# A change to a kernel

A Trainium2 kernel in Tile. Each change is traced through the code before it is run; then its result is given, and at the end why.

## The inputs

From the reference program:

~~~python
D_MODEL = 1024
BATCH = 1
SEQ = 512
DEPTH = 1
N_META = 16
ATT_HEADS = 4
ATT_HEAD_DIM = 64
ATT_V_DIM = 2 * ATT_HEAD_DIM
REC_HEADS = 4
REC_DK = 128
REC_DV = 128
ATT_WIDTH = ATT_HEADS * ATT_V_DIM
REC_WIDTH = REC_HEADS * REC_DV
MIX_WIDTH = ATT_WIDTH + REC_WIDTH
COL_SIZES = (
    ATT_HEADS * 2 * ATT_HEAD_DIM,
    ATT_HEADS * 2 * ATT_HEAD_DIM,
    ATT_WIDTH,
    REC_HEADS * REC_DK,
    REC_HEADS * REC_DK,
    REC_WIDTH,
    REC_WIDTH,
)
IN_COLS = sum(COL_SIZES)
SPLIT_POINTS = tuple(int(v) for v in np.cumsum(COL_SIZES)[:-1])
Q_BLOCK = 128
REC_CHUNK = 64
ROPE_THETA = 10000.0
PEER_HEADS = 8
PEER_QUERY_DIM = 256
N_KEYS = 128
N_EXPERTS = N_KEYS * N_KEYS
PEER_TOPK = 16
PEER_BLOCK = 128
EPS = 1e-6
DEPTH_2 = 4
N_MIXERS = 3
EXPAND = 2
D_INNER = EXPAND * D_MODEL
POOL_WINDOWS = (2, 4, 8, 16)
N_POOL_GROUPS = len(POOL_WINDOWS)
POOL_GROUP = D_INNER // N_POOL_GROUPS
CONV_WIDTH = 3
N_HEADS = 16
QK_NOPE_DIM = 128
QK_ROPE_DIM = 64
Q_LORA_RANK = 384
def setup_inputs(seed=0):
    out = dict(first_inputs(seed))
    for name, value in second_inputs(seed + 1).items():
        if name != "x":
            out[name + "_2"] = value
    return out
def setup_inputs(seed=0):
    import zlib
    import numpy as np
    out = dict(_drawn_inputs(seed))
    spreads = {}
    factors = {'diff_lambda_k2': 4.173,
     'pool_norm_2': 2.777,
     'pool_scale_2': 3.941,
     'conv_norm_2': 2.79,
     'mla_norm_2': 8.0,
     'mla_q_norm_2': 8.0,
     'mla_kv_norm_2': 8.0,
     'final_norm_2': 2.795}
    for name, (base, spread) in spreads.items():
        noise = np.random.default_rng([zlib.crc32(name.encode()), seed]).standard_normal(out[name].shape)
        drawn = base * np.exp(spread * noise) if base else spread * noise
        out[name] = __import__('jax').numpy.asarray(drawn.astype(out[name].dtype))
    for name, factor in factors.items():
        out[name] = (out[name] * factor).astype(out[name].dtype)
    return out
~~~

## The kernel

This version passes the check below. Parts that the changes do not touch are left out, as marked.

~~~python
import math
from contextlib import ExitStack
import numpy as np
import concourse.bass as bass
import concourse.tile as tile
from concourse import mybir
from concourse._compat import with_exitstack
F32 = mybir.dt.float32
F32R = mybir.dt.float32r
F16 = mybir.dt.float16
U32 = mybir.dt.uint32
U16 = mybir.dt.uint16
I32 = mybir.dt.int32
AF = mybir.ActivationFunctionType
OP = mybir.AluOpType
AX = mybir.AxisListType
PSUM = bass.MemoryType.PSUM
DRAM = bass.MemoryType.DRAM
NM = 16
S = 512
T = NM + S
D = 1024
KT = D // 128
H1 = 4
HD = 64
NH2 = 16
EPS = 1e-6
LAM_INIT = 0.8 - 0.6 * math.exp(-0.3 * 0)
ATT_SCALE2 = (128 + 64) ** -0.5
NEG = -1e30
GSCALE = 2.0 ** 14
MAGIC = 12582912.0
SHIFT = 18.0
# ... lines 34 to 45 stand in the diff
for _name, _w in (("cos", T), ("sin", T), ("perm", 128), ("causal", 128), ("lev", 8 * 128),
                  ("invcnt", 64), ("invf", 1)):
    _c[_name] = (_n, _w)
    _n += _w
CST_COLS = _n
_v = {}
_n = 0
for _name, _w in (("mix", 8), ("ffn", 8), ("fin", 8), ("pool0", 8), ("pool1", 8), ("conv", 8),
                  ("mla", 8), ("fin2", 8), ("ps0", 16), ("ps1", 16), ("cw", 48), ("qn", 3),
                  ("kvn", 2), ("lb", 8), ("recn", 4), ("subln", 1), ("lam", 4)):
# ... lines 56 to 67 stand in the diff
               stop=None):
    nc = tc.nc
    vector, scalar, gpsimd, tensor, sync = nc.vector, nc.scalar, nc.gpsimd, nc.tensor, nc.sync
    cp = ctx.enter_context(tc.tile_pool(name="cp", bufs=1))
    hp = ctx.enter_context(tc.tile_pool(name="hp", bufs=1))
    wp = ctx.enter_context(tc.tile_pool(name="wp", bufs=4))
    xp = ctx.enter_context(tc.tile_pool(name="xp", bufs=KT))
    np_ = ctx.enter_context(tc.tile_pool(name="np", bufs=1))
    pm = ctx.enter_context(tc.tile_pool(name="pm", bufs=8, space=PSUM))
    cs = cp.tile([128, CST_COLS - 2 * T - 8 * 128], F32, name="cs")
    vc = cp.tile([128, VEC_COLS], F32, name="vc")
    c0 = _c["perm"][0]
    def ccol(name):
        o, w = _c[name]
        if o > _c["lev"][0]:
            o -= 8 * 128
        return cs[:, o - c0:o - c0 + w]
    def vcol(name, i=0, n=1):
        o, w = _v[name]
        return vc[:, o + i:o + i + n]
    H = hp.tile([128, KT, T], F32, name="H")
    scalar.dma_start(vc, vec)
    l0 = _c["lev"][0]
    h = [H[:, kt, NM:] for kt in range(KT)]
    ident = cp.tile([128, 128], F32, name="ident")
    gpsimd.memset(ident, 1.0)
    gpsimd.affine_select(ident, ident, pattern=[[-1, 128]], base=0, channel_multiplier=1,
                         compare_op=OP.is_equal, fill=0.0)
# ... lines 96 to 99 left out
    mshift = cp.tile([128, 1], F32, name="mshift")
    gpsimd.memset(mshift, -SHIFT)
    def load_x():
        for kt in range(KT):
            sync.dma_start(H[:, kt], xT[kt])
# ... lines 105 to 107 left out
    def ptile():
        return pm.tile([128, 512], F32, name="mm")
    def load_w(src, n=1024, pool=None, bufs=None):
        pool = pool or wp
        raw = wp.tile([128, 1024], F32, name="wraw", bufs=3)
        sync.dma_start(raw[:, :n], src)
        hi = pool.tile([128, 1024], F32R, name="whi", bufs=bufs)
        scalar.copy(hi[:, :n], raw[:, :n])
        lo = pool.tile([128, 1024], F32R, name="wlo", bufs=bufs)
        vector.tensor_sub(lo[:, :n], raw[:, :n], hi[:, :n].bitcast(F32))
        return hi, lo
    def mm3(ps, sh, sl, mh, ml, start, stop):
        tensor.matmul(ps, sh, mh, start=start, stop=False)
        tensor.matmul(ps, sh, ml, start=False, stop=False)
        tensor.matmul(ps, sl, mh, start=False, stop=stop)
    def mm_steps(ps, w, off, x, stride=128):
        hi, lo = w
        us = 3 * x[0][0].shape[1] / 2400.0
        for k, (xh, xl) in enumerate(x):
            o = off + k * stride
            mm3(ps, hi[:, o:o + 128], lo[:, o:o + 128], xh, xl, k == 0, k == len(x) - 1)
            yield us
    def mm_tile(*args, **kw):
        for _ in mm_steps(*args, **kw):
            pass
    def rstd(ss, n, scale):
        p = ss.shape[0]
        t = np_.tile([128, 32], F32, name="rs_t", bufs=2)
        vector.tensor_scalar(t[:p, :n], ss, scale, EPS, op0=OP.mult, op1=OP.add)
        r = np_.tile([128, 32], F32, name="rs_r", bufs=3)
        gpsimd.tensor_tensor(r[:p, :n], t[:p, :n], mhalf[:p, :n], op=OP.pow)
        return r
    def bcast_cols(ps, r, c, n=4, off=0):
        for t in range(n):
            tensor.matmul(ps[:, off + t * 128:off + (t + 1) * 128],
                          r[:, c + t:c + t + 1].to_broadcast([128, 128]), ident, start=True, stop=True)
    def sumsq(tiles, scales=None, two=False):
        acc = None
        n = tiles[0].shape[1]
        for i, t in enumerate(tiles):
            sq = np_.tile([128, T], F32, name="sq", bufs=2)
            scalar.activation(sq[:, :n], t, AF.Square, scale=scales[:, i:i + 1] if scales is not None else 1.0)
            if two and i == len(tiles) - 1:
                return acc, sq
            if acc is None:
                acc = sq
            else:
                a2 = np_.tile([128, T], F32, name="acc", bufs=2)
                gpsimd.tensor_tensor(a2[:, :n], acc[:, :n], sq[:, :n], op=OP.add)
                acc = a2
        return acc
    def norm_r(acc, width):
        ss = ptile()
        parts = acc if isinstance(acc, tuple) else (acc,)
        for t in range(4):
            for p in parts:
                tensor.matmul(ss[:, t:t + 1], p[:, t * 128:(t + 1) * 128], ones[:, 0:1], start=p is parts[0],
                              stop=p is parts[-1])
        return rstd(ss[:, 0:4], 4, 1.0 / width)
    def spread(r):
        pb = ptile()
        bcast_cols(pb, r, 0)
        rb = np_.tile([128, T], F32, name="rb", bufs=2)
        scalar.copy(rb[:, :512], pb)
        return rb[:, :512]
    def split(x32, n=512, tagp="x", pool=None, bufs=None):
        pool = pool or xp
        hi = pool.tile([128, T if tagp == "x" else n], F32R, name=tagp + "h", bufs=bufs)
        lo = pool.tile([128, T if tagp == "x" else n], F32R, name=tagp + "l", bufs=bufs)
        scalar.copy(hi[:, :n], x32)
        vector.tensor_sub(lo[:, :n], x32, hi[:, :n].bitcast(F32))
        return hi[:, :n], lo[:, :n]
    def split_scaled(src, wc, n=512):
# ... lines 181 to 186 left out
        for dp in range(4):
# ... lines 188 to 193 left out
        for _ in out_steps(wsrc, parts):
            pass
    def puller(feed):
        turn = [0]
# ... lines 198 to 218 left out
    def token_mix():
        with tc.tile_pool(name="b1", bufs=1, reuse_waits="tile") as bp:
            def at(name="a"):
                return bp.tile([128, T], F32, name="a", bufs=20)
            pre = {16: load_w(w_in[16])}
# ... lines 224 to 226 left out
            acc = sumsq([H[:, kt] for kt in range(KT)])
# ... lines 228 to 267 left out
            rb = bp.tile([128, T], F32, name="rb1")
# ... lines 269 to 307 left out
            def proj_tok(i, v):
                ws = [load_w(w_tok[i, k2]) for k2 in range(4)]
# ... lines 310 to 321 left out
            def rec_mm(hd):
                pf = yield from proj_all(16 + hd)
                pq = yield from proj_real(12 + hd)
# ... lines 325 to 341 left out
            def rec_head(hd, kf, f, q):
# ... lines 343 to 345 left out
                tiles = [slice(NM + j * 128, NM + (j + 1) * 128) for j in range(4)]
# ... lines 347 to 357 left out
                while b < 512:
# ... lines 359 to 387 left out
                    tp = tv.rearrange("p (n two) -> p n two", two=2)
# ... lines 389 to 426 left out
            def att_proj(hd):
                kT, qT = at(), at()
# ... lines 429 to 432 left out
            def att_scores(kT, qT, i):
# ... lines 434 to 436 left out
                for p in range(2):
                    rows = slice(p * 64, (p + 1) * 64)
# ... lines 439 to 453 left out
                    scalar.activation(s[:, :nk], s[:, :nk], AF.Sigmoid, bias=cf[:, p:p + 1],
                                      scale=rq8[:, i:i + 1], accum_out=cf[:, 4 + p:5 + p])
# ... lines 456 to 460 left out
                vector.scalar_tensor_tensor(w[:, :nk], pr[0][:, :nk], cf[:, 6:7], pr[1][:, :nk],
                                            op0=OP.mult, op1=OP.add)
                return w
            def att_head(hd, kT, qT):
                po = None
                ws = {0: att_scores(kT, qT, 0)}
                yield
                for i in range(4):
                    nk = NM + (i + 1) * 128
                    if i < 3:
                        ws[i + 1] = att_scores(kT, qT, i + 1)
                        yield
                    w = ws.pop(i)
                    pt = ptile()
                    for j in range(i + 1):
                        tensor.transpose(pt[:, j * 128:(j + 1) * 128], w[:, NM + j * 128:NM + (j + 1) * 128], ident)
                    pt2 = ptile()
                    tensor.transpose(pt2[:NM, :128], w[:, :NM], ident)
                    wT = at()
                    scalar.copy(wT[:, :nk - NM], pt[:, :nk - NM])
                    wm = bp.tile([NM, 128], F32, name="wm", bufs=2)
                    scalar.copy(wm, pt2[:NM, :128])
                    yield
                    while 0 not in have:
                        yield
                    po = po or ptile()
                    vs = slice(hd * 128, (hd + 1) * 128)
                    qs = slice(i * 128, (i + 1) * 128)
# ... lines 489 to 492 left out
                yield from head_norm(hd, po, subw)
            heads = [None] * 8
            rgs = [None] * 4
            def head_norm(i, po, wc):
                o = at()
                scalar.copy(o[:, :512], po)
                sq = at()
                gpsimd.tensor_tensor(sq[:, :512], o[:, :512], o[:, :512], op=OP.mult)
                yield
                ss = ptile()
                for t in range(4):
                    tensor.matmul(ss[:, t:t + 1], sq[:, t * 128:(t + 1) * 128], ones[:, 0:1], start=True, stop=True)
# ... lines 505 to 511 left out
            def gate_proj(hd):
                sg = at()
                ps = yield from proj_real(24 + hd)
                silu_to(sg[:, :512], ps, rb[:, NM:])
                rgs[hd] = sg
            vr = bp.tile([128, 5, 512], F32, name="vt", bufs=2)
            va = bp.tile([128, 5, 512], F32, name="vt", bufs=2)
            live, ready, late, have = [], [], [], set()
            def base():
                def throttle():
                    while len(ready) > 1:
# ... lines 523 to 532 left out
                for hd in (2, 3):
                    yield from throttle()
                    p0 = yield from rec_mm(hd)
                    rec_start(hd, *p0)
                    yield from throttle()
                    yield from att_proj(hd - 1)
                yield from throttle()
                yield from att_proj(3)
                for hd in range(4):
                    yield from gate_proj(hd)
                while None in heads[4:]:
                    yield None
                parts = []
                for hd in range(4):
                    o = heads[4 + hd]
                    vector.tensor_tensor(o[:, :512], o[:, :512], rgs[hd][:, :512], op=OP.mult)
                    parts.append(split(o[:, :512]))
                yield from out_steps(w_out[1], parts)
            feed = [base()]
            pull = puller(feed)
            while feed or live or ready:
                while ready and len(live) < 3:
                    live.append(ready.pop(0))
                    pull(START)
                if not live:
                    pull(1.0)
                for g in list(live):
                    if next(g, live) is live:
                        live.remove(g)
                    pull(FILL1)
            accumulate_out(w_out[0], [split(o[:, :512]) for o in heads[:4]])
# ... lines 564 to 570 stand in the diff
                srcs += [u_t[e] for e in range(gr * 8, gr * 8 + 8) if e >= EARLY]
                srcs += [v_t[gr * 4 + q2, half] for half in range(2) for q2 in range(4)]
            ws = []
            def ahead():
                while srcs and len(ws) <= AHEAD:
                    ws.append(load_w(srcs.pop(0)))
            def next_w():
# ... lines 578 to 599 stand in the diff
        def list_scores(c, q):
            ps = ptile()
# ... lines 602 to 666 stand in the diff
                rep = bp.tile([128, 128], F32, name="rep", bufs=2)
                vector.max(tv[:, hd, 0:8], cand[:, hd])
                vector.max_index(tp[:, hd, 0:8], tv[:, hd, 0:8], cand[:, hd])
# ... lines 670 to 750 stand in the diff
            mm_tile(ps[:, :ND], next_w(), 0, xn)
            if e % 2 == 0:
                hid[0] = bp.tile([128, 2, ND], F32, name="hid", bufs=2)
# ... lines 754 to 857 stand in the diff
        parts = []
        for n, gr in enumerate(order):
            if gr * 8 >= EARLY:
                parts = []
                for q in range(8):
                    ps = ptile()
                    mm_tile(ps[:, :ND], next_w(), 0, xn)
                    a = np_.tile([128, T], F32, name="acc", bufs=2)
                    scalar.activation(a[:, :ND], ps[:, :ND], AF.Gelu)
                    parts += weighted([a[:, :ND]], g, q)
                    slot()
            coming = []
            nxt = order[n + 1] if n < 15 else None
            if n < 15:
                g = get_gates(nxt)
            for half in range(2):
                acc = [ptile() for _ in range(4)]
                for q2 in range(4):
                    if half and nxt is not None and nxt * 8 < EARLY:
                        hh = bp.tile([128, 2, ND], F32, name="hh", bufs=2)
                        sync.dma_start(hh, hid_d[nxt * 4 + q2])
                        w = next_w()
                        coming += weighted([hh[:, q] for q in range(2)], g, q2 * 2)
                    else:
                        w = next_w()
                    for q in range(2):
                        mh, ml = parts[q2 * 2 + q]
                        for dt in range(4):
                            sl = slice(q * 512 + dt * 128, q * 512 + (dt + 1) * 128)
                            mm3(acc[dt][:, :ND], w[0][:, sl], w[1][:, sl], mh, ml, q2 + q == 0, q2 * 2 + q == 7)
                    slot()
                for dt in range(4):
# ... lines 890 to 897 stand in the diff
        for kt in range(KT):
            vector.scalar_tensor_tensor(h[kt], h[kt], vcol("fin2", kt), rb, op0=OP.mult, op1=OP.mult)
    def pool_layer(L):
        with tc.tile_pool(name="pl", bufs=1, reuse_waits="tile") as bp:
            pre = [load_w(pw_in[L, c]) for c in range(2)]
            if L == 0:
                w12 = bp.tile([128, KT], F32, name="w12")
                vector.tensor_tensor(w12, vcol("fin", 0, KT), vcol("pool0", 0, KT), op=OP.mult)
            else:
                w12 = vcol("pool1", 0, KT)
            xw = [split_scaled(h[kt], w12[:, kt:kt + 1]) for kt in range(KT)]
            rb = None
            if L == 0:
                acc0 = sumsq(h)
                acc1 = bp.tile([128, 512], F32, name="acc1")
                vector.tensor_copy(acc1, acc0[:, :512])
                acc = sumsq(h, vcol("fin", 0, KT))
            else:
                acc = sumsq(h)
            def first_norm():
                ss = ptile()
                for t in range(4):
                    ts_ = slice(t * 128, (t + 1) * 128)
                    tensor.matmul(ss[:, t:t + 1], acc1[:, ts_], ones[:, 0:1], start=True, stop=True)
                    tensor.matmul(ss[:, 4 + t:5 + t], acc[:, ts_], ones[:, 0:1], start=True, stop=True)
                sc = bp.tile([128, 16], F32, name="sc")
                r1 = rstd(ss[:, 0:4], 4, 1.0 / D)
                vector.tensor_tensor(sc[:, 0:4], r1[:, 0:4], r1[:, 0:4], op=OP.mult)
                vector.tensor_tensor(sc[:, 4:8], sc[:, 0:4], ss[:, 4:8], op=OP.mult)
                r2 = rstd(sc[:, 4:8], 4, 1.0 / D)
                vector.tensor_tensor(sc[:, 8:12], r1[:, 0:4], r2[:, 0:4], op=OP.mult)
                return sc[:, 8:12], r1
            def first_apply(r1):
                rb1 = spread(r1)
                for kt in range(KT):
                    vector.scalar_tensor_tensor(h[kt], h[kt], vcol("fin", kt), rb1, op0=OP.mult, op1=OP.mult)
            def u_mm(g, c):
                wt = pre.pop(0) if pre else load_w(pw_in[L, g * 4 + c])
                ps = ptile()
                mm_tile(ps, wt, 0, xw)
                return ps
            def u_pool(g, ps):
                w = WINDOWS[g]
                u = bp.tile([128, T], F32, name="u", bufs=4)
                gpsimd.memset(u[:, :NM], 0.0)
                vector.tensor_tensor(u[:, NM:], ps, rb, op=OP.mult)
                s, k = u, 1
                while k < w:
                    s2 = bp.tile([128, T], F32, name="s", bufs=3)
                    lo = 2 * k - 1
                    vector.tensor_tensor(s2[:, lo:], s[:, lo:], s[:, lo - k:T - k], op=OP.add)
                    s, k = s2, 2 * k
                p = bp.tile([128, 512], F32, name="p", bufs=2)
                vector.scalar_tensor_tensor(p, s[:, NM:], 1.0 / w, u[:, NM:], op0=OP.mult, op1=OP.subtract)
                f = bp.tile([128, 16], F32, name="f", bufs=2)
                vector.tensor_tensor(f[:, :w], s[:, NM:NM + w], ccol("invcnt")[:, g * 16:g * 16 + w], op=OP.mult)
                vector.tensor_tensor(p[:, :w], f[:, :w], u[:, NM:NM + w], op=OP.subtract)
                return split(p, tagp="pp", pool=bp, bufs=6)
            def z_mm(g, c):
                wt = load_w(pw_in[L, 16 + g * 4 + c])
                ps = ptile()
                mm_tile(ps, wt, 0, xw)
                return ps
            def z_part(g, first):
                res = []
                for c in range(4):
                    ps = first if first is not None and c == 0 else z_mm(g, c)
                    z = bp.tile([128, 512], F32, name="zz", bufs=5)
                    vector.tensor_tensor(z, ps, rb, op=OP.mult)
                    scalar.activation(z, z, AF.Silu)
                    res.append(z)
                return res
            def grp_part(g, pooled, z):
                res = []
                for c2 in range(2):
                    wt = load_w(pw_grp[L, g, c2])
                    for e in range(2):
                        c = 2 * c2 + e
                        ps = ptile()
                        mm_tile(ps, wt, e * 512, pooled)
                        vector.scalar_tensor_tensor(z[c], ps, vcol("ps%d" % L, g * 4 + c), z[c], op0=OP.mult, op1=OP.mult)
                        res.append(split(z[c], tagp="mx", pool=bp, bufs=6))
# ... lines 980 to 983 left out
            else:
                r = norm_r(acc, D)
            pz = z_mm(0, 0)
            rb = spread(r)
# ... lines 988 to 998 left out
    def conv_layer():
        with tc.tile_pool(name="cl", bufs=1, reuse_waits="tile") as bp:
            pre = {c: load_w(cw_in[c]) for c in (16, 32)}
            xw = [split_scaled(h[kt], vcol("conv", kt)) for kt in range(KT)]
            acc = sumsq(h)
# ... lines 1004 to 1011 left out
            done = {}
# ... lines 1013 to 1017 left out
            rb = spread(r)
# ... lines 1019 to 1045 left out
    def mla_layer():
        with tc.tile_pool(name="ml", bufs=1, reuse_waits="tile") as bp:
            def tt():
                return bp.tile([128, 512], F32, name="t", bufs=16)
            pre = [load_w(mw_in[c]) for c in range(2)]
            xw = [split_scaled(h[kt], vcol("mla", kt)) for kt in range(KT)]
            acc = sumsq(h)
# ... lines 1053 to 1055 left out
                t1 = np_.tile([128, T], F32, name="sq", bufs=2)[:, :512]
# ... lines 1057 to 1086 left out
            for c in range(6):
                if c == 4:
                    r = norm_r(acc, D)
                if c == 5:
                    rb = spread(r)
# ... lines 1092 to 1106 left out
                sg = np_.tile([128, T], F32, name="sq", bufs=2)
# ... lines 1108 to 1186 left out
            def unit_a(e, i):
                nk = (i + 1) * 128
                qs = slice(i * 128, (i + 1) * 128)
                rows = slice((e % 2) * 64, (e % 2) * 64 + 64)
# ... lines 1191 to 1199 left out
                scalar.activation(s[:, :nk], ps[:, :nk], AF.Sigmoid, bias=cf[:, 1:2], scale=rqs[:, i:i + 1],
                                  accum_out=cf[:, 2:3])
# ... lines 1202 to 1204 left out
            def unit_b(e, i):
                s = st[e, i]
                nk = (i + 1) * 128
                pt = ptile()
# ... lines 1209 to 1223 left out
            def base():
# ... lines 1225 to 1272 left out
    steps = [("mix", token_mix), ("peer", peer), ("pool0", lambda: pool_layer(0)), ("conv", conv_layer), ("mla", mla_layer),
# ... lines 1274 to 1278 left out
        if stop is None or name in stop:
# ... lines 1280 to 1351 left out
    a["w_q"] = _tiles(g["peer_w_query"][0], 8)
# ... lines 1353 to 1381 left out
def kernel(**inputs):
# ... lines 1383 to 1388 left out
    for name in _ARGS:
        arrays[f"in_{name}_dram"] = packed[name]
        args.append(nc.dram_tensor(f"in_{name}_dram", packed[name].shape, mybir.dt.from_np(packed[name].dtype),
                                   kind="ExternalInput").ap())
    args.append(nc.dram_tensor("out_0_dram", (KT, 128, S), F32, kind="ExternalOutput").ap())
# ... lines 1394 to 1398 left out
~~~

## The check

Each version is built for the chip and then run in the instruction-level simulator with its race detector on. The run must end, and the outputs must be finite and agree with the reference within bounds. A version can fail by a data race, a semaphore race, a deadlock, NaN or inf, wrong values, a read of memory that it has not written, or a refusal by the build. The simulator fills memory that was never written with NaN and refuses most reads of bytes that still belong to an earlier tile. Tile gives a tile its slot at its first write; tiles of one tag take their slots in the order in which the code first writes them, while other ready work may be reordered; a deadlock over slots is found when the kernel is built.

## Change 1, to the kernel above

~~~diff
--- before.py
+++ after.py
@@ -34,12 +34,14 @@
 FILL = 1.8
 FILL1 = 1.1
 START = 2.0
-SIDE = 3.8
+SIDE = 2.6
 AHEAD = 2
-GROUPS = 1.6
-EARLY = 88
-NG = 64
-ND = 512 - NG
+EARLY = 80
+FEW_EARLY = 32
+ROWS = 3
+HB = 8
+GB = 16
+ND = 384
 WINDOWS = (2, 4, 8, 16)
 _c = {}
 _n = 0
@@ -56,12 +58,7 @@
     _v[_name] = (_n, _w)
     _n += _w
 VEC_COLS = _n
-SEGS = []
-_o = 0
-for _a in range(8):
-    SEGS.append((_a, _o, 16 // (_a + 1)))
-    _o += 16 // (_a + 1)
-NCAND = _o + 8
+NCAND = 80
 @with_exitstack
 def tile_model(ctx: ExitStack, tc: tile.TileContext, xT, cst, vec, pos, w_in, w_tok, w_out, w_q, subk,
                u_t, v_t, u_rows, v_rows, pw_in, pw_grp, pw_out, cw_in, cw_out, mw_in, mw_q, mw_k, mw_v, mw_out, out,
@@ -564,7 +561,7 @@
     def peer():
         with tc.tile_pool(name="ped", bufs=1, space=DRAM, reuse_waits="tile") as dp:
             hid_d = dp.tile([EARLY // 2, 128, 2, ND], F32, name="hid_d")
-            g_d = dp.tile([16, 128, ND // 32, 8, 32], F32, name="g_d")
+            g_d = dp.tile([16, 128, ND // GB, 8, GB], F32, name="g_d")
             order = list(range(EARLY // 8, 16)) + list(range(EARLY // 8))
             srcs = [u_t[e] for e in range(EARLY)]
             for gr in order:
@@ -578,22 +575,77 @@
                 ahead()
                 return ws.pop(0)
             with tc.tile_pool(name="pg", bufs=1, reuse_waits="tile") as gp:
+                few = Few(gp)
                 with tc.tile_pool(name="pe", bufs=1, reuse_waits="tile") as bp:
-                    few = peer_early(gp, bp, hid_d, g_d, ahead, next_w)
+                    with tc.manual_schedule():
+                        xn = peer_early(bp, hid_d, g_d, ahead, next_w, few)
                 with tc.tile_pool(name="pv", bufs=1, reuse_waits="tile") as bp:
                     with tc.manual_schedule():
-                        peer_late(gp, bp, hid_d, g_d, order, next_w, *few)
-    def peer_early(gp, bp, hid_d, g_d, ahead, next_w):
+                        peer_late(bp, hid_d, g_d, order, next_w, xn, few)
+    class Few:
+        def __init__(self, gp):
+            self.gp = gp
+            self.xg = gp.tile([128, 1024], F32, name="xg")
+            self.gi = gp.tile([128, 128], I32, name="gi")
+            self.gg = gp.tile([128, 128], F32, name="gg")
+            self.done = 0
+            self.steps = None
+        def start(self):
+            self.steps = self.run()
+        def upto(self, n):
+            while self.steps is not None and self.done < n:
+                if next(self.steps, None) is None:
+                    self.steps = None
+                else:
+                    self.done += 1
+        def run(self):
+            gp = self.gp
+            hid = gp.tile([128, 128], F32, name="hidg")
+            act = gp.tile([128, 128], F32, name="actg")
+            y = gp.tile([128, 1024], F32, name="yg")
+            rows = []
+            def fetch(n):
+                table, j = (u_rows, n) if n < 128 else (v_rows, n - 128)
+                t = gp.tile([128, 1024], F32, name="row", bufs=ROWS)
+                gpsimd.indirect_dma_start(out=t, out_offset=None, in_=table,
+                                          in_offset=bass.IndirectOffsetOnAxis(ap=self.gi[:, j:j + 1], axis=0))
+                rows.append(t)
+            for n in range(ROWS - 1):
+                fetch(n)
+            for n in range(256):
+                if n + ROWS - 1 < 256:
+                    fetch(n + ROWS - 1)
+                t = rows.pop(0)
+                j = n % 128
+                if n < 128:
+                    vector.scalar_tensor_tensor(t, t, 1.0, self.xg, op0=OP.mult, op1=OP.mult, accum_out=hid[:, j:j + 1])
+                    if j % 16 == 15:
+                        js = slice(j - 15, j + 1)
+                        scalar.activation(act[:, js], hid[:, js], AF.Gelu)
+                        vector.tensor_tensor(act[:, js], act[:, js], self.gg[:, js], op=OP.mult)
+                elif j == 0:
+                    vector.tensor_scalar(y, t, act[:, j:j + 1], None, op0=OP.mult)
+                else:
+                    vector.scalar_tensor_tensor(y, t, act[:, j:j + 1], y, op0=OP.mult, op1=OP.add)
+                yield n + 1
+            for q in range(2):
+                ps = ptile()
+                for kt in range(4):
+                    c = (q * 4 + kt) * 128
+                    tensor.transpose(ps[:, kt * 128:(kt + 1) * 128], y[:, c:c + 128], ident)
+                hs = H[:, q * 4:(q + 1) * 4, NM + ND:]
+                vector.tensor_tensor(hs, hs, ps.rearrange("p (k t) -> p k t", k=4), op=OP.add)
+    def peer_early(bp, hid_d, g_d, ahead, next_w, few):
         sk = bp.tile([128, 16, 128], F32, name="sk")
         sync.dma_start(sk, subk)
         pre = [load_w(w_q[c]) for c in range(2)]
         xw = [split_scaled(h[kt], vcol("ffn", kt)) for kt in range(KT)]
         acc = sumsq(h)
-        iota50 = bp.tile([128, NCAND], F32, name="iota50")
-        gpsimd.iota(iota50, pattern=[[1, NCAND]], base=0, channel_multiplier=0,
+        iotax = bp.tile([128, 128, HB], F16, name="iotax")
+        gpsimd.iota(iotax, pattern=[[1, 128], [0, HB]], base=0, channel_multiplier=0,
                     allow_small_or_imprecise_dtypes=True)
-        iota16 = bp.tile([128, 128], F16, name="iota16")
-        gpsimd.iota(iota16, pattern=[[1, 128]], base=0, channel_multiplier=0,
+        iotaa = bp.tile([128, 16, 16], F16, name="iotaa")
+        gpsimd.iota(iotaa, pattern=[[1, 16], [0, 16]], base=0, channel_multiplier=0,
                     allow_small_or_imprecise_dtypes=True)
         sv = [bp.tile([128, 8, 2, 16], F32, name="sv%d" % t) for t in range(4)]
         si = [bp.tile([128, 8, 2, 16], U32, name="si%d" % t) for t in range(4)]
@@ -602,65 +654,76 @@
             for t in range(4):
                 tensor.matmul(ps[:, t * 128:(t + 1) * 128], q[:, t * 128:(t + 1) * 128], sk[:, c, :],
                               start=True, stop=True)
-            for t in range(4):
-                p = ps[:, t * 128:(t + 1) * 128]
-                v8 = sv[t][:, c // 2, c % 2]
-                i8 = si[t][:, c // 2, c % 2]
-                rep = bp.tile([128, 128], F32, name="rep", bufs=2)
-                vector.max(v8[:, 0:8], p)
-                vector.max_index(i8[:, 0:8], v8[:, 0:8], p)
-                vector.match_replace(rep, v8[:, 0:8], p, -3.0e38)
-                vector.max(v8[:, 8:16], rep)
-                vector.max_index(i8[:, 8:16], v8[:, 8:16], rep)
+            def take():
+                for t in (3, 0, 1, 2):
+                    p = ps[:, t * 128:(t + 1) * 128]
+                    v8 = sv[t][:, c // 2, c % 2]
+                    i8 = si[t][:, c // 2, c % 2]
+                    rep = bp.tile([128, 128], F32, name="rep", bufs=2)
+                    vector.max(v8[:, 0:8], p)
+                    vector.max_index(i8[:, 0:8], v8[:, 0:8], p)
+                    vector.match_replace(rep, v8[:, 0:8], p, -3.0e38)
+                    vector.max(v8[:, 8:16], rep)
+                    vector.max_index(i8[:, 8:16], v8[:, 8:16], rep)
+                    yield 1.7
+            return take()
+        xn = []
+        def experts_x():
+            pt = None
+            for kt in range(KT):
+                t = np_.tile([128, T], F32, name="sq", bufs=2)
+                vector.scalar_tensor_tensor(t[:, :512], h[kt], vcol("ffn", kt), rb[0], op0=OP.mult, op1=OP.mult)
+                xn.append(split(t[:, :ND], ND))
+                if kt % 4 == 0:
+                    pt = ptile()
+                tensor.transpose(pt[:, kt % 4 * 128:(kt % 4 + 1) * 128], t[:, ND:512], ident)
+                if kt % 4 == 3:
+                    scalar.copy(few.xg[:, (kt - 3) * 128:(kt + 1) * 128], pt)
+        side = []
+        def some(us):
+            while us > 0 and side:
+                c = next(side[0], None)
+                if c is None:
+                    side.pop(0)
+                else:
+                    us -= c
+        rb, r = [None], [None]
+        ws = list(pre)
         last = None
         for c in range(16):
-            w = pre[c] if c < 2 else load_w(w_q[c])
+            if c + 2 < 16:
+                ws.append(load_w(w_q[c + 2]))
+            else:
+                ahead()
+            if c == 5:
+                r[0] = norm_r(acc, D)
+            if c == 6:
+                rb[0] = spread(r[0])
             ps = ptile()
-            mm_tile(ps, w, 0, xw)
-            if c == 4:
-                r = norm_r(acc, D)
-            if c == 5:
-                rb = spread(r)
+            mm_tile(ps, ws.pop(0), 0, xw)
             if last is not None:
-                list_scores(c - 1, last)
-            last = bp.tile([128, 512], F32, name="qT", bufs=3)
+                side.append(list_scores(c - 1, last))
+            last = bp.tile([128, 512], F32, name="qT", bufs=2)
             scalar.copy(last, ps)
-        xn = []
-        if NG:
-            xd = [bp.tile([128, 4, 128], F32, name="qT", bufs=3) for _ in range(2)]
-            xg = gp.tile([128, 1024], F32, name="xg")
-            gi = gp.tile([128, 64], I32, name="gi")
-            gg = gp.tile([128, 64], F32, name="gg")
-        for kt in range(KT):
-            t = np_.tile([128, T], F32, name="sq", bufs=2)
-            vector.scalar_tensor_tensor(t[:, :512], h[kt], vcol("ffn", kt), rb, op0=OP.mult, op1=OP.mult)
-            xn.append(split(t[:, :ND], ND))
-            if NG:
-                for q in range(2):
-                    gpsimd.tensor_copy(xd[kt // 4][:, kt % 4, q * NG:(q + 1) * NG], t[:, ND:512])
-        ahead()
-        list_scores(15, last)
-        iT = bp.tile([128, ND], F32, name="iT")
-        jT = bp.tile([128, ND], F32, name="jT")
-        gT = bp.tile([128, ND], F32, name="gT")
-        gL = bp.tile([128, ND], F32, name="gL")
+            some(4.0)
+        experts_x()
+        side.append(list_scores(15, last))
+        iT = bp.tile([128, ND], F16, name="iT")
+        jT = bp.tile([128, ND], F16, name="jT")
+        gT = bp.tile([128, ND], F16, name="gT")
+        gL = bp.tile([128, ND], F16, name="gL")
         def topk(tt):
             svt = sv[tt]
-            sf = bp.tile([128, 8, 2, 16], F32, name="sf", bufs=1)
+            sf = bp.tile([128, 8, 2, 16], F16, name="sf", bufs=1)
             vector.tensor_copy(sf, si[tt])
             cand = bp.tile([128, 8, NCAND], F32, name="cand", bufs=1)
-            ecand = bp.tile([128, 8, NCAND], F32, name="ecand", bufs=1)
-            for a, off, nb in SEGS:
-                vector.tensor_tensor(cand[:, :, off:off + nb], svt[:, :, 0, a:a + 1].to_broadcast([128, 8, nb]),
-                                     svt[:, :, 1, 0:nb], op=OP.add)
-                vector.scalar_tensor_tensor(ecand[:, :, off:off + nb],
-                                            sf[:, :, 0, a:a + 1].to_broadcast([128, 8, nb]), 128.0,
-                                            sf[:, :, 1, 0:nb], op0=OP.mult, op1=OP.add)
-            vector.tensor_tensor(cand[:, :, NCAND - 8:], svt[:, :, 0, 8:16],
-                                 svt[:, :, 1, 0:1].to_broadcast([128, 8, 8]), op=OP.add)
-            vector.scalar_tensor_tensor(ecand[:, :, NCAND - 8:], sf[:, :, 0, 8:16], 128.0,
-                                        sf[:, :, 1, 0:1].to_broadcast([128, 8, 8]), op0=OP.mult, op1=OP.add)
-            yield 4.0
+            vector.tensor_tensor(cand[:, :, 0:16], svt[:, :, 0, 0:1].to_broadcast([128, 8, 16]), svt[:, :, 1, :], op=OP.add)
+            vector.tensor_tensor(cand[:, :, 16:72].rearrange("p h (a b) -> p h a b", b=8),
+                                 svt[:, :, 0, 1:8].rearrange("p h (a o) -> p h a o", o=1).to_broadcast([128, 8, 7, 8]),
+                                 svt[:, :, 1, None, 0:8].to_broadcast([128, 8, 7, 8]), op=OP.add)
+            vector.tensor_tensor(cand[:, :, 72:80], svt[:, :, 0, 8:16], svt[:, :, 1, 0:1].to_broadcast([128, 8, 8]),
+                                 op=OP.add)
+            yield 1.6
             tv = bp.tile([128, 8, 16], F32, name="tv", bufs=1)
             tp = bp.tile([128, 8, 16], U32, name="tp", bufs=1)
             for hd in range(8):
@@ -670,81 +733,100 @@
                 vector.match_replace(rep[:, :NCAND], tv[:, hd, 0:8], cand[:, hd], -3.0e38)
                 vector.max(tv[:, hd, 8:16], rep[:, :NCAND])
                 vector.max_index(tp[:, hd, 8:16], tv[:, hd, 8:16], rep[:, :NCAND])
-                yield 0.65
-            tpf = bp.tile([128, 8, 16], F32, name="tpf", bufs=1)
-            vector.tensor_copy(tpf, tp)
-            ex = bp.tile([128, 8, 16], F32, name="ex", bufs=1)
-            for hd in range(8):
-                for k in range(16):
-                    junk = bp.tile([128, NCAND], F32, name="junk", bufs=2)
-                    vector.scalar_tensor_tensor(junk, iota50, tpf[:, hd, k:k + 1], ecand[:, hd],
-                                                op0=OP.is_equal, op1=OP.mult, accum_out=ex[:, hd, k:k + 1])
-                yield 2.8
-            exi = bp.tile([128, 3, 128], I32, name="exi", bufs=1)
+                yield 1.5
+            rci = bp.tile([128, 2, 128], U32, name="rci", bufs=1)
+            rc = bp.tile([128, 2, 128], F32, name="rc", bufs=1)
+            tpv = tp.rearrange("p h k -> p (h k)")
+            vector.tensor_scalar(rci[:, 0], tpv, 3, None, op0=OP.logical_shift_right)
+            vector.tensor_scalar(rci[:, 1], tpv, 7, None, op0=OP.bitwise_and)
+            vector.tensor_copy(rc, rci)
+            e9 = bp.tile([128, 128], F32, name="e9", bufs=1)
+            ab = bp.tile([128, 2, 8, 16], F16, name="ab", bufs=1)
+            abv = ab.rearrange("p x h k -> p x (h k)")
+            vector.scalar_tensor_tensor(e9, rc[:, 0], 9.0, rc[:, 1], op0=OP.is_equal, op1=OP.mult)
+            vector.tensor_sub(rc[:, 1], rc[:, 1], e9)
+            yield 1.2
+            b8 = bp.tile([128, 128], F32, name="b8", bufs=1)
+            vector.tensor_scalar(b8, rc[:, 0], 1.0, 8.0, op0=OP.is_equal, op1=OP.mult)
+            vector.tensor_add(abv[:, 1], rc[:, 1], b8)
+            vector.tensor_scalar(rc[:, 0], rc[:, 0], -1.0, 0.0, op0=OP.add, op1=OP.max)
+            vector.tensor_add(abv[:, 0], rc[:, 0], e9)
+            yield 0.8
             ij = bp.tile([128, 3, 128], F32, name="ij", bufs=1)
-            vector.tensor_copy(exi[:, 0], ex.rearrange("p h k -> p (h k)"))
-            if NG and tt == 3:
-                vector.tensor_copy(gi[64:], exi[64:, 0, 64:])
-                gpsimd.dma_start(gi[:64], exi[64:, 0, :64])
-            vector.tensor_scalar(exi[:, 1], exi[:, 0], 127, None, op0=OP.bitwise_and)
-            vector.tensor_scalar(exi[:, 2], exi[:, 0], 7, None, op0=OP.logical_shift_right)
-            vector.tensor_copy(ij[:, 0], exi[:, 2])
-            vector.tensor_copy(ij[:, 1], exi[:, 1])
+            sh4 = [128, 8, 16, 16]
+            for x in range(2):
+                eq = bp.tile([128, 8, 16, 16], F16, name="eq", bufs=1)
+                vector.tensor_tensor(eq, ab[:, x, :, None, :].to_broadcast(sh4), iotaa[:, None, :, :].to_broadcast(sh4),
+                                     op=OP.is_equal)
+                vector.tensor_tensor(eq, eq, sf[:, :, x, :].rearrange("p h (a o) -> p h a o", o=1).to_broadcast(sh4),
+                                     op=OP.mult)
+                yield 3.3
+                vector.tensor_reduce(ij[:, x].rearrange("p (h k) -> p h k", h=8), eq.rearrange("p h a k -> p h k a"),
+                                     axis=AX.X, op=OP.add)
+                yield 2.2
+            if tt == 3:
+                exf = bp.tile([128, 128], F32, name="e9", bufs=1)
+                vector.scalar_tensor_tensor(exf, ij[:, 0], 128.0, ij[:, 1], op0=OP.mult, op1=OP.add)
+                vector.tensor_copy(few.gi, exf)
             gt = ij[:, 2].rearrange("p (h k) -> p h k", h=8)
             sh = [128, 8, 16]
             vector.tensor_tensor(gt, tv, tv[:, :, 0:1].to_broadcast(sh), op=OP.subtract)
-            scalar.activation(gt, gt, AF.Sigmoid, bias=mshift, scale=r[:, tt:tt + 1])
+            scalar.activation(gt, gt, AF.Sigmoid, bias=mshift, scale=r[0][:, tt:tt + 1])
+            yield 0.5
             z = bp.tile([128, 16], F32, name="z", bufs=2)
             vector.tensor_reduce(z[:, 0:8], gt, axis=AX.X, op=OP.add)
             vector.reciprocal(z[:, 8:16], z[:, 0:8])
-            vector.tensor_tensor(gt, gt, z[:, 8:16].rearrange("p (h o) -> p h o", o=1).to_broadcast(sh), op=OP.mult)
-            if NG and tt == 3:
-                vector.tensor_copy(gg[64:], ij[64:, 2, 64:])
-                gpsimd.dma_start(gg[:64], ij[64:, 2, :64])
-            yield 4.0
-            pt = ptile()
-            for a in range(3):
-                tensor.transpose(pt[:, a * 128:(a + 1) * 128], ij[:, a], ident)
-            n = min(ND - tt * 128, 128)
-            ts_ = slice(tt * 128, tt * 128 + n)
-            scalar.copy(iT[:, ts_], pt[:, 0:n])
-            scalar.copy(jT[:, ts_], pt[:, 128:128 + n])
-            scalar.activation(gT[:, ts_], pt[:, 256:256 + n], AF.Copy, scale=GSCALE)
-            g16 = bp.tile([128, 128], F16, name="g16", bufs=1)
-            vector.tensor_copy(g16[:, :n], gT[:, ts_])
-            vector.tensor_sub(gL[:, ts_], gT[:, ts_], g16[:, :n])
-            yield 0.5
-        def hot(n):
-            oj = bp.tile([128, 128], F16, name="oj", bufs=16)
-            oi = bp.tile([128, 2, 128], F16, name="oi", bufs=16)
-            gpsimd.tensor_scalar(oj, iota16, jT[:, n:n + 1], None, op0=OP.is_equal)
-            if n % 2:
+            if tt == 3:
+                gt = few.gg.rearrange("p (h k) -> p h k", h=8)
+            vector.tensor_tensor(gt, ij[:, 2].rearrange("p (h k) -> p h k", h=8),
+                                 z[:, 8:16].rearrange("p (h o) -> p h o", o=1).to_broadcast(sh), op=OP.mult)
+            yield 0.6
+            if tt == 3:
+                few.start()
+                return
+            ts_ = slice(tt * 128, tt * 128 + 128)
+            def turn():
+                pt = ptile()
+                for a in range(3):
+                    tensor.transpose(pt[:, a * 128:(a + 1) * 128], ij[:, a], ident)
+                scalar.copy(iT[:, ts_], pt[:, 0:128])
+                scalar.copy(jT[:, ts_], pt[:, 128:256])
+                scalar.activation(gT[:, ts_], pt[:, 256:384], AF.Copy, scale=GSCALE)
+                vector.scalar_tensor_tensor(gL[:, ts_], pt[:, 256:384], GSCALE, gT[:, ts_], op0=OP.mult, op1=OP.subtract)
+            pend.append(turn)
+            yield 0.3
+            for nb in range(tt * 128 // GB, (tt + 1) * 128 // GB):
+                yield from gates(nb)
+        def gates(nb):
+            stg = bp.tile([128, 128, GB], F32, name="stg", bufs=2)
+            for h8 in range(GB // HB):
+                ns = slice(nb * GB + h8 * HB, nb * GB + (h8 + 1) * HB)
+                sh = [128, 128, HB]
+                oj = bp.tile([128, 128, HB], F16, name="oj", bufs=2)
+                oe = bp.tile([128, 128, HB], F16, name="oe", bufs=1)
+                oi = [bp.tile([128, 128, HB], F16, name="oi%d" % q, bufs=2) for q in range(2)]
+                vector.tensor_tensor(oj, iotax, jT[:, None, ns].to_broadcast(sh), op=OP.is_equal)
+                vector.tensor_tensor(oe, iotax, iT[:, None, ns].to_broadcast(sh), op=OP.is_equal)
+                yield 1.2
                 for q, g in enumerate((gT, gL)):
-                    vector.tensor_scalar(oi[:, q], iota16, iT[:, n:n + 1], g[:, n:n + 1], op0=OP.is_equal, op1=OP.mult)
-            else:
-                oe = bp.tile([128, 128], F16, name="oe", bufs=4)
-                vector.tensor_scalar(oe, iota16, iT[:, n:n + 1], None, op0=OP.is_equal)
-                for q, g in enumerate((gT, gL)):
-                    scalar.activation(oi[:, q], oe, AF.Copy, scale=g[:, n:n + 1])
-            return oj, oi
-        def gates(nb):
-            stg = bp.tile([128, 128, 32], F32, name="stg", bufs=2)
-            def dense(q4, ohs):
-                ps = ptile()
-                for q, (oj, oi) in enumerate(ohs):
-                    pq = ps[:, q * 128:(q + 1) * 128]
-                    tensor.matmul(pq, oj, oi[:, 0], start=True, stop=False)
-                    tensor.matmul(pq, oj, oi[:, 1], start=False, stop=True)
-                scalar.activation(stg[:, :, q4 * 4:(q4 + 1) * 4].rearrange("p i n -> p n i"),
-                                  ps.rearrange("p (n i) -> p n i", n=4), AF.Copy, scale=1.0 / GSCALE)
-                if q4 == 7:
-                    sync.dma_start(g_d[:, :, nb].rearrange("b p i n -> p b (i n)"),
-                                   stg.rearrange("p (b i) n -> p b (i n)", b=16))
-            for q4 in range(8):
-                ohs = [hot(nb * 32 + q4 * 4 + q) for q in range(4)]
-                pend.append(lambda q4=q4, ohs=ohs: dense(q4, ohs))
-                yield
-        pend, ready = [], []
+                    vector.tensor_tensor(oi[q], oe, g[:, None, ns].to_broadcast(sh), op=OP.mult)
+                def dense(oj=oj, oi=oi, h8=h8, q4=0):
+                    ps = ptile()
+                    for q in range(4):
+                        pq = ps[:, q * 128:(q + 1) * 128]
+                        n = q4 * 4 + q
+                        tensor.matmul(pq, oj[:, :, n], oi[0][:, :, n], start=True, stop=False)
+                        tensor.matmul(pq, oj[:, :, n], oi[1][:, :, n], start=False, stop=True)
+                    o = h8 * HB + q4 * 4
+                    scalar.activation(stg[:, :, o:o + 4].rearrange("p i n -> p n i"),
+                                      ps.rearrange("p (n i) -> p n i", n=4), AF.Copy, scale=1.0 / GSCALE)
+                    if o + 4 == GB:
+                        sync.dma_start(g_d[:, :, nb].rearrange("b p i n -> p b (i n)"),
+                                       stg.rearrange("p (b i) n -> p b (i n)", b=16))
+                for q4 in range(HB // 4):
+                    pend.append(lambda q4=q4, f=dense: f(q4=q4))
+                yield 1.2
+        pend = []
         hid = [None]
         def u_tile(e):
             ps = ptile()
@@ -754,104 +836,35 @@
             scalar.activation(hid[0][:, e % 2], ps[:, :ND], AF.Gelu)
             if e % 2:
                 scalar.dma_start(hid_d[e // 2], hid[0])
-        tiles = (3, 0, 1, 2)
-        def all_topk():
-            for tt in tiles:
-                yield from topk(tt)
-                ready.append(tt)
-        def all_gates():
-            for tt in tiles:
-                for nb in range(tt * 4, min(tt * 4 + 4, ND // 32)):
-                    while tt not in ready:
-                        yield None
-                    for _ in gates(nb):
-                        yield 1
-        tk, gs = all_topk(), all_gates()
-        us, groups = -4.0, 0.0
+        side += [topk(tt) for tt in (3, 0, 1, 2)]
         for e in range(EARLY):
-            us += SIDE
-            groups += GROUPS
-            while groups > 0:
-                c = next(gs, 0)
-                if c is None:
-                    groups = min(groups, 1.0)
-                    break
-                if c == 0:
-                    break
-                groups -= 1
-                us -= 1.2
-            while us > 0:
-                us -= next(tk, 1000.0)
             now, pend[:] = pend[:], []
             u_tile(e)
+            few.upto(min(few.done + 1, int((e + 1) * FEW_EARLY / EARLY)))
+            some(SIDE)
             for f in now:
                 f()
-            if NG and e in (2, 3):
-                pt = ptile()
-                for q in range(4):
-                    tensor.transpose(pt[:, q * 128:(q + 1) * 128], xd[e - 2][:, q], ident)
-                scalar.copy(xg[:, (e - 2) * 512:(e - 1) * 512], pt)
-        for _ in tk:
-            pass
-        for c in gs:
-            while pend:
-                pend.pop(0)()
-        while pend:
-            pend.pop(0)()
-        return (xn,) + ((xg, gi, gg) if NG else (None,) * 3)
-    def peer_late(gp, bp, hid_d, g_d, order, next_w, xn, xg, gi, gg):
-        def gathered():
-            hid = bp.tile([128, 64], F32, name="hidg")
-            act = bp.tile([128, 64], F32, name="actg")
-            y = bp.tile([128, 1024], F32, name="yg")
-            vector.memset(y, 0.0)
-            rows = []
-            def fetch(n):
-                table, j = (u_rows, n) if n < 64 else (v_rows, n - 64)
-                t = bp.tile([128, 1024], F32, name="row", bufs=3)
-                gpsimd.indirect_dma_start(out=t, out_offset=None, in_=table,
-                                          in_offset=bass.IndirectOffsetOnAxis(ap=gi[:, j:j + 1], axis=0))
-                rows.append(t)
-            for n in range(2):
-                fetch(n)
-            for n in range(128):
-                if n + 2 < 128:
-                    fetch(n + 2)
-                t = rows.pop(0)
-                j = n % 64
-                if n < 64:
-                    vector.scalar_tensor_tensor(t, t, 1.0, xg, op0=OP.mult, op1=OP.mult, accum_out=hid[:, j:j + 1])
-                    if j % 16 == 15:
-                        js = slice(j - 15, j + 1)
-                        scalar.activation(act[:, js], hid[:, js], AF.Gelu)
-                        vector.tensor_tensor(act[:, js], act[:, js], gg[:, js], op=OP.mult)
-                else:
-                    vector.scalar_tensor_tensor(y, t, act[:, j:j + 1], y, op0=OP.mult, op1=OP.add)
-                yield n
-            fold = hid
-            vector.tensor_tensor(fold, ident[:, :64], ident[:, 64:], op=OP.add)
-            ps = ptile()
-            for kt in range(KT):
-                tensor.matmul(ps[:, kt * 64:(kt + 1) * 64], y[:, kt * 128:(kt + 1) * 128], fold, start=True, stop=True)
-            for kt in range(KT):
-                vector.tensor_tensor(h[kt][:, ND:], h[kt][:, ND:], ps[:, kt * 64:(kt + 1) * 64], op=OP.add)
-        few = gathered() if NG else iter(())
-        slots = [0.0]
+        while side or pend:
+            some(5.0)
+            now, pend[:] = pend[:], []
+            for f in now:
+                f()
+        return xn
+    def peer_late(bp, hid_d, g_d, order, next_w, xn, few):
+        slots = [0, few.done]
         def slot():
-            slots[0] += 128.0 / (256 - EARLY - 6)
-            while slots[0] > 0:
-                next(few, None)
-                slots[0] -= 1.0
+            slots[0] += 1
+            few.upto(slots[1] + (256 - slots[1]) * slots[0] // (256 - EARLY - 6))
         def weighted(srcs, g, q):
             ms = []
             for src in srcs:
                 m = np_.tile([128, T], F32, name="sq", bufs=2)
-                vector.tensor_tensor(m[:, :ND].rearrange("p (a b) -> p a b", b=32),
-                                     src.rearrange("p (a b) -> p a b", b=32), g[:, :, q + len(ms), :], op=OP.mult)
+                vector.tensor_tensor(m[:, :ND].rearrange("p (a b) -> p a b", b=GB),
+                                     src.rearrange("p (a b) -> p a b", b=GB), g[:, :, q + len(ms), :], op=OP.mult)
                 ms.append(m)
             return [split(m[:, :ND], ND, tagp="m", pool=bp, bufs=12) for m in ms]
         def get_gates(g):
-            t = bp.tile([128, ND // 32, 8, 32], F32, name="g", bufs=2)
+            t = bp.tile([128, ND // GB, 8, GB], F32, name="g", bufs=2)
             sync.dma_start(t, g_d[g])
             return t
         g = get_gates(order[0])
@@ -890,8 +903,7 @@
                     hd = h[half * 4 + dt][:, :ND]
                     vector.tensor_tensor(hd, hd, acc[dt][:, :ND], op=OP.add)
             parts = coming
-        for _ in few:
-            pass
+        few.upto(10 ** 6)
     def final_norm():
         rb = ptile()
         bcast_cols(rb, norm_r(sumsq(h, two=True), D), 0)
~~~

### Trace

1. Hunks in order.
- Constants: `EARLY` 88 to 80, `ND` 448 to 384, new `FEW_EARLY=32`, `ROWS=3`, `HB=8`, `GB=16`; `NCAND` 50 to 80.
- `g_d` becomes [16,128,24,8,16].
- `peer`: class `Few` holds `xg`, `gi`, `gg` in `gp`; `peer_early` moves under `manual_schedule`; `Few.run` adds tags `hidg`, `actg`, `yg`, `row` (bufs 3) and a tail of transposes into `H`.
- `peer_early`: `iotax`, `iotaa` in F16; `list_scores` returns generator `take`, which holds an `mm` tile; `experts_x`, `side`, `some`; `qT` bufs 3 to 2; weights loaded two ahead; `iT`, `jT`, `gT`, `gL` in F16.
- `topk`: new `cand` layout, decode through `rci`, `rc`, `e9`, `b8`, `ab`, `eq`; deferred `turn`; `gates` in blocks of 8 tokens; new loop over `pend`.
- `peer_late`: `slot` calls `few.upto`; `GB` views; final `few.upto(10 ** 6)`.

2. Does the tail of `Few.run` execute? After `yield 256`, `done` is 256; `upto(10 ** 6)` calls `next` again, the transposes and the add are traced, `next` returns None. `y` is first written at `j == 0` by `tensor_scalar`, so dropping the memset leaves no unwritten read. The add has one PSUM input, shape [128,4,128] on both sides. `row`: two fetched ahead plus the one in use make 3 slots, each reader written before the fetch that needs its slot.

3. Candidates. Columns 0:16 hold a=0; 16:72 hold a=1..7, b=0..7; 72:80 hold a=8..15, b=0. Rank pair (a,b) can be in the top 16 only if (a+1)(b+1) ≤ 16, so a=1 needs b ≤ 7. All such pairs are covered once.

4. Decode, row = p>>3, col = p&7.
- p=5: row 0, e9=0, b8=0; b=5, a=max(-1,0)=0.
- p=12: row 1, b8=8, b=12, a=0.
- p=27: row 3, col 3; a=2, b=3, and 16+(2-1)·8+3=27 agrees.
- p=75: row 9, col 3; e9=3, b=0, a=8+3=11, column 72+3.
`b8` reads `rc[:, 0]` before it is decremented. `eq[p,h,a,k]` is (ab==a)·sf[a], summed over a into F32 `ij`; indices up to 127 are exact in F16. `exf` = i·128+j ≤ 16383, exact. `exf` takes tag `e9`, whose earlier tile was last read before `yield 0.8`.

5. Query loop: is `last` consumed in time? `list_scores(c-1)` issues its matmuls at once, before the next `qT` tile is written, so 2 slots suffice. `whi` has 4 slots: at trip c the live ones are c, c+1, c+2. At c=14 `ahead()` fills the `ws` of `peer` to 3 while w14 and w15 are held: 5 tiles. The fifth waits for `mm_tile` of w14, which needs only w14's `hi` and `lo`. Those were written earlier; the waiting `scalar.copy(hi)` of u2 blocks only later work on ScalarE. `vector.tensor_sub(lo)` of u2 likewise waits on w14's matmuls, which need nothing later from VectorE except a PSUM slot. Step 6 tests that slot.

6. PSUM slots, tag `mm`, 8 slots. Each `take` costs 4×1.7=6.8; `some(4.0)` runs 3 steps a trip (4→2.3→0.6→-1.1), a new `take` brings 4. After trip c, 3c of 4c steps are done. After c=13: 39 steps, 9 generators done, 13 made, 4 score tiles live. Trip 14 needs `ps`: 4 live, earlier projection tiles freed by ScalarE copies that precede the blocked copy. A slot is free, so w14's matmuls run and step 5 closes. After c=15: 45 steps, 11 done, 4 live; `experts_x` adds `pt` briefly, `list_scores(15)` makes 5 live, `u_tile` one more. The count stays under 8.

7. `r[0]` has tag `rs_r`, bufs 3, with no other `rstd` before its last use. `experts_x` writes `xh`/`xl` (8 slots) after all readers of `xw`. `few.xg` receives the transposed tokens 384..511, which is tile 3; `topk(3)` writes `gi` and `gg` before `few.start()`.

8. Order of `turn` against `gates`. The loop reads:
`now, pend[:] = pend[:], []`; `u_tile(e)`; `some(SIDE)`; `for f in now: f()`.
Anything appended during `some` of trip e is taken into `now` at trip e+1 and runs after `some` of trip e+1. In `topk(0)`, `pend.append(turn)` precedes `yield 0.3`; the next step is `gates(0)`, whose first lines are `vector.tensor_tensor(oj, iotax, jT[:, None, ns]...)` and the same on `iT`.
- Case A: budget remains after 0.3. `gates(0)` is traced in the same `some`, with `turn` still in `pend`.
- Case B: the 0.3 ends the call. At trip e+1 `now` holds `turn`, but `some(SIDE)` comes first, with `us`=2.6>0, and traces the reads of `jT` and `iT`.
In both cases the read is traced before `turn`.

9. Which case? Costs near the end of `topk(0)`: each call starts at 2.6. A `yield 3.3` ends any call. For x=1: 3.3 ends a call; the next call runs 2.2 (0.4 left), then 0.5 (-0.1), ends. The next call runs 0.6 (2.0), 0.3 (1.7), then `gates(0)` step one, 1.2 (0.5), then step two, which reads `gT` and `gL`. Case A holds. With about 19 `take` steps and `topk(3)` ahead, this falls near trip 35, inside the 80 trips.

10. Who writes `jT[:, 0:8]` before that read? Only `turn` writes `iT`, `jT`, `gT`, `gL`; `topk(3)` returns before `turn` and writes none. So at the trace point of the read, the tile `jT` has no write at all. Dependences follow trace order: the read has no producer, and the later `scalar.copy(jT[:, ts_], ...)` becomes a write after it. The same holds for tiles 1 and 2 at columns 128:136 and 256:264. The lines of `manual_schedule` are not printed; whether the builder refuses a read of a tile with no slot is undecided. In the simulator the bytes belong to an earlier tile or are unwritten.

11. Remaining places. `turn` reads `ij` (bufs 1) one trip later, well before the next `topk` writes it. `oi0`/`oi1`/`oj` have 2 slots: `dense` is deferred up to two calls of `some`, each tracing 3 steps of 1.2, about 1.5 blocks. Block 0 is appended in trip e; trip e+1 traces block 1 and step one of block 2, writing a third `oj` before `dense(0)` is traced. `dense(0)` needs only earlier VectorE output and PSUM, so TensorE can free the slot, unless `u_tile(e+2)` ordering interferes; it follows `dense(0)`. A slot deadlock is possible but not shown. `gL` is an F16 output in SBUF from one PSUM input, legal. Space: `row`, `yg`, `xg` add 20 KiB alive during `pe`, `eq` 4 KiB, `oj`/`oe`/`oi` 14 KiB against 13 KiB removed, `stg` halves to 16 KiB; the full total cannot be formed from the printed lines.

12. Ranking. A build refusal for space, slots or the unslotted read would come first but is only possible. The read of `jT`, `iT`, `gT`, `gL` in `gates(0)` ahead of `turn` is certain on every schedule of this trace. The forecast is a read of memory not yet written.

Verdict before the run: it reads memory that it has not written, or goes out of bounds (chance of passing: 4 in 100).

### Result

The version read memory that it had not written, or went out of bounds.

~~~text
RuntimeError: Attempt to read data for sbuf tensor jT_4037 (id: 579) accessed memory that's potentially conflicting with
  - a_2616 (line 219, id: 346)
~~~

## Trying a fix

Steps 8 to 10 found it: `jT_4037` (id 579) is the unproduced `jT`; `a_2616` (id 346, line 219) is an `at()` tile of `token_mix` that owned those bytes. `turn` must be traced before `gates`; calling it where it is appended serves all three tiles.

~~~diff
--- before.py
+++ after.py
@@ -794,5 +794,5 @@
                 scalar.activation(gT[:, ts_], pt[:, 256:384], AF.Copy, scale=GSCALE)
                 vector.scalar_tensor_tensor(gL[:, ts_], pt[:, 256:384], GSCALE, gT[:, ts_], op0=OP.mult, op1=OP.subtract)
-            pend.append(turn)
+            turn()
             yield 0.3
             for nb in range(tt * 128 // GB, (tt + 1) * 128 // GB):
~~~

Each tile's `iT`, `jT`, `gT` and `gL` columns are now written in the trace before `gates` reads them. `turn` needs only earlier VectorE results and one `mm` slot, and `dense` stays deferred, so the slot pattern that was already built barely moves. The remaining risk is a fault hidden behind this read: wrong values from the new decode or the gathered tail, or a race, none found by recounting the printed lines. Chance of passing: 83 in 100.

The patched version passed the check.

The pass confirms the cause: with `turn()` traced inside `topk`, every read in `gates` has its producer, and the values held in the simulator, though not run on a chip. The patch cures the fault. It gives up only the deferral of `turn`: the three transposes are now traced before the next `u_tile` instead of after it. The deferral of `dense` stays, and the printed code shows no other deferred writer traced after its readers.

## Why change 1 failed

The rule comes from the code and the check: dependences follow trace order, and most reads of bytes still owned by an earlier tile, like these of VectorE, are refused. Before the change the copies stood inline in `topk`, and `all_gates` waited on `while tt not in ready`.

A chip would be harmed too (not run): the reads precede their only writer, so stale bytes become indices and gates for the first tokens of tiles 0 to 2.

The trace in hindsight. Steps 8 and 10 decided it, with the true cause.

- Step 2, the tail of `Few.run` traced by `upto(10 ** 6)`: false. `slot` is called 176 times, and with `few.done` at 32 on entry the 171st call asks for 32 + 224·171//170 = 257, which traces the tail inside the last group. The tail does execute, as step 2 concluded.
- Step 9, "near trip 35": false. `take` ends at e=9, `topk(3)` at e=17, and `gates(0)` starts at e=25.
- Step 11, "`row`, `yg`, `xg` add 20 KiB": false. `xg` already stood in `gp`; `row` 12 KiB plus `yg` 4 KiB add 16 KiB.

The result settles the open doubts: the build refused neither the space, the slots nor the read of unwritten `jT`. Step 10 left that last point open because the lines of `manual_schedule` are not printed. The third `oj` of step 11 caused no deadlock: the patched version still traces `some` ahead of the `dense` calls, and it passed.

To carry over. When a change defers a write into a queue of callbacks while other code goes on to read the same bytes, run the driver loop by hand and check that the callback is traced before the first read, both when the budget ends at the deferral and when it does not.
